# A change to a kernel

A Trainium2 kernel in raw Bass. Each change is traced through the code before it is run; then its result is given, and at the end why.

## The inputs

From the reference program:

~~~python
D_MODEL = 2048
BATCH = 1
SEQ = 512
DEPTH = 1
HEAD_DIM = 64
DIFF_HEADS = D_MODEL // 4 // (2 * HEAD_DIM)
FOX_HEADS = D_MODEL // 4 // HEAD_DIM
NSA_HEADS = D_MODEL // 2 // HEAD_DIM
NSA_GROUPS = 4
NSA_HPG = NSA_HEADS // NSA_GROUPS
CMP_BLOCK = 32
CMP_STRIDE = 16
CMP_HIDDEN = 256
SEL_BLOCK = 64
SEL_TOPK = 16
WINDOW = 512
QBLK = 128
NUM_BUCKETS = 32
MAX_DISTANCE = 128
N_GROUPS = 8
EXPERTS_PER_GROUP = 8
N_EXPERTS = N_GROUPS * EXPERTS_PER_GROUP
TOP_K_EXPERTS = 2
D_EXPERT = D_MODEL // 8
MOE_CHUNK = 128
RMS_EPS = 1e-6
NEG_INF = -1e30
SEL_FORCE = 1e4
D_IN = sum(SPLIT_SIZES)
D_MIX = DIFF_HEADS * 2 * HEAD_DIM + FOX_HEADS * HEAD_DIM + NSA_HEADS * HEAD_DIM
kernel_name = "hybrid_diff_fox_nsa_hmoe"
_drawn_inputs = setup_inputs
def setup_inputs(seed: int = 0) -> dict:
    key = jax.random.key(seed)
    ks = jax.random.split(key, 24)
    def nrm(k, shape, scale):
        return jax.random.normal(k, shape, jnp.float32) * scale
    return {
        "x": nrm(ks[0], (BATCH, SEQ, D_MODEL), 1.0),
        "ln1": 1.0 + nrm(ks[1], (DEPTH, D_MODEL), 0.02),
        "w_in": nrm(ks[2], (DEPTH, D_MODEL, D_IN), D_MODEL ** -0.5),
        "diff_lambda": nrm(ks[3], (DEPTH, 4, HEAD_DIM), 0.1),
        "diff_subln": 1.0 + nrm(ks[4], (DEPTH, 2 * HEAD_DIM), 0.02),
        "fox_bf": 1.0 + 3.0 * jax.random.uniform(ks[5], (DEPTH, FOX_HEADS), jnp.float32),
        "cmp_pos_k": nrm(ks[6], (DEPTH, CMP_BLOCK, HEAD_DIM), 0.1),
        "cmp_w1_k": nrm(ks[7], (DEPTH, CMP_BLOCK * HEAD_DIM, CMP_HIDDEN), (CMP_BLOCK * HEAD_DIM) ** -0.5),
        "cmp_w2_k": nrm(ks[8], (DEPTH, CMP_HIDDEN, HEAD_DIM), CMP_HIDDEN ** -0.5),
        "cmp_pos_v": nrm(ks[9], (DEPTH, CMP_BLOCK, HEAD_DIM), 0.1),
        "cmp_w1_v": nrm(ks[10], (DEPTH, CMP_BLOCK * HEAD_DIM, CMP_HIDDEN), (CMP_BLOCK * HEAD_DIM) ** -0.5),
        "cmp_w2_v": nrm(ks[11], (DEPTH, CMP_HIDDEN, HEAD_DIM), CMP_HIDDEN ** -0.5),
        "t5_table": nrm(ks[12], (NUM_BUCKETS, DIFF_HEADS + NSA_HEADS), 0.5),
        "w_out": nrm(ks[13], (DEPTH, D_MIX, D_MODEL), D_MIX ** -0.5),
        "ln2": 1.0 + nrm(ks[14], (DEPTH, D_MODEL), 0.02),
        "router_group_w": nrm(ks[15], (DEPTH, D_MODEL, N_GROUPS), D_MODEL ** -0.5),
        "router_group_b": nrm(ks[16], (DEPTH, N_GROUPS), 0.01),
        "router_expert_w": nrm(ks[17], (DEPTH, D_MODEL, N_EXPERTS), D_MODEL ** -0.5),
        "router_expert_b": nrm(ks[18], (DEPTH, N_EXPERTS), 0.01),
        "w_gate": nrm(ks[19], (DEPTH, N_EXPERTS, D_MODEL, D_EXPERT), D_MODEL ** -0.5),
        "w_up": nrm(ks[20], (DEPTH, N_EXPERTS, D_MODEL, D_EXPERT), D_MODEL ** -0.5),
        "w_down": nrm(ks[21], (DEPTH, N_EXPERTS, D_EXPERT, D_MODEL), D_EXPERT ** -0.5),
        "ln_f": 1.0 + nrm(ks[22], (D_MODEL,), 0.02),
    }
def setup_inputs(seed=0):
    import zlib
    import numpy as np
    out = dict(_drawn_inputs(seed))
    spreads = {}
    factors = {'diff_lambda': 8.0,
     'diff_subln': 13.616,
     'cmp_pos_k': 42.181,
     'router_group_b': 16.552,
     'router_expert_b': 27.818,
     'ln_f': 7.974,
     'cmp_w1_k': 2.998,
     'cmp_w2_k': 2.75,
     'cmp_pos_v': 4.65,
     'ln2': 5.193}
    for name, (base, spread) in spreads.items():
        noise = np.random.default_rng([zlib.crc32(name.encode()), seed]).standard_normal(out[name].shape)
        drawn = base * np.exp(spread * noise) if base else spread * noise
        out[name] = __import__('jax').numpy.asarray(drawn.astype(out[name].dtype))
    for name, factor in factors.items():
        out[name] = (out[name] * factor).astype(out[name].dtype)
    return out
~~~

## The kernel

This version passes the check below. Parts that the changes do not touch are left out, as marked.

~~~python
import math
from contextlib import ExitStack
import numpy as np
import concourse.bass as bass
from concourse import mybir
F32 = mybir.dt.float32
F32R = mybir.dt.float32r
BF16 = mybir.dt.bfloat16
I32 = mybir.dt.int32
U32 = mybir.dt.uint32
ALU = mybir.AluOpType
ACT = mybir.ActivationFunctionType
# ... lines 13 to 15 left out
T = 512
NT = T // P
KT = D // P
HD = 64
# ... lines 20 to 33 left out
N_GROUPS = 8
PER_GROUP = 8
E_ALL = N_GROUPS * PER_GROUP
D_EXPERT = D // 8
# ... lines 38 to 42 left out
assert min(SEL_TOPK, T // SEL_BLOCK) == T // SEL_BLOCK and WINDOW >= T
_SIZES = (512, 512, 512, 512, 512, 512, FOX_HEADS, 1024, 256, 256, 256, 256, 256, 256, 3 * NSA_HEADS)
(AQ, AK, AV, BQ, BK, BV, BF, CQ, CKC, CVC, CKS, CVS, CKW, CVW, CG) = [sum(_SIZES[:i]) for i in range(15)]
D_IN = sum(_SIZES)
# ... lines 47 to 64 left out
NSA_STEPS = [step for qb in range(NT)
             for step in [("cmp", 0, qb)] + [(kind, pair, qb) for pair in range(2)
# ... lines 67 to 69 left out
assert DIFF_HEADS == UNITS and FOX_HEADS == 2 * UNITS and GROUPS == UNITS
# ... lines 71 to 81 left out
    for g, (kind, u) in enumerate(HEADS):
# ... lines 83 to 92 left out
COLUMNS = column_tiles()
# ... lines 94 to 99 left out
LANDED = [16 * sum(LOADS[i] for i in range(n % RING, n + 1, RING)) for n in range(ALL_WEIGHTS)]
def stagings(n, on_act):
    g, name, _ = COLUMNS[n]
# ... lines 103 to 109 left out
STAGED_A = [sum(stagings(i, True) for i in range(n)) for n in range(ALL_TILES + 1)]
STAGED_V = [sum(stagings(i, False) for i in range(n)) for n in range(ALL_TILES + 1)]
TURNED = [sum(COLUMNS[i][1] in ("misc", "v") for i in range(n)) for n in range(ALL_TILES + 1)]
def fillings():
    out = [([], []) for _ in range(len(ALL))]
    for g in range(len(HEADS) - 1):
        lo, hi = max(START[g] - LOOK, 0), START[g + 1] - LOOK
        slots = [(n, half) for n in range(lo, hi) for half in range(2 if len(STEPS[HEADS[g][0]]) == NT else 1)]
        if len(slots) < 4:
            (n, half), last = slots[0], slots[-1]
            for i in range(FIRST[g + 1], FIRST[g + 2]):
                out[n][half].append((i, 0, KT, False))
                n, half = last
# ... lines 123 to 127 left out
        turns = sum(COLUMNS[i][1] == "v" for i in tiles)
        places, at = len(slots) - turns, 0
        for j, i in enumerate(tiles):
            parts = (j + 1) * places // len(tiles) - j * places // len(tiles)
            assert parts > 0
# ... lines 133 to 140 left out
        assert at == len(slots)
# ... lines 142 to 149 left out
def split_parts():
# ... lines 151 to 157 left out
                ends[tile] = z
    out = {place: [] for place in places}
    for i in range(SPLIT_V, ALL_TILES):
        window = [z for z in range(ends[i - 2] + (2 if COLUMNS[i - 2][1] == "k" else 1), begins[i]) if places[z][0] < NSA0 or places[z][1] == 1]
        window = window[:-1] if len(window) > 3 else window
        for part in range(4):
            out[places[window[part * len(window) // 4]]].append((i, part))
    return out
SPLIT_V = FIRST[9] + 1
SPLITS = split_parts()
OUT_V = ALL_TILES + NT + 1
for a in range(NT + 1):
    for part in range(4):
        step = OUT_FIRST - LOOK * 2 + part if a == 0 else OUT_FIRST + NT * (a - 1) + min(part, 2)
        SPLITS[step, 1].append((ALL_TILES + a, part))
PASSES = T // CAP
PER = PER_GROUP
SLOTS = 6
CHUNKS = 3 * E_ALL
# ... lines 177 to 189 stand in the diff
    return None if n in ONCE else n if n < SLOTS else (n - len(ONCE)) % FAST_SLOTS
def loads_before(n):
    return sum(signals_of(i) for i in range(n) if slot_of(i) == slot_of(n))
def signals_of(n):
    return 4 if any(n in pair for pair in QUARTERED) else 1
# ... lines 195 to 201 stand in the diff
    p = np.arange(P)
    c[:, C_IDENT:C_IDENT + P] = np.eye(P, dtype=np.float32)
    c[:, C_TRI:C_TRI + TRI_W] = p[:, None] <= np.arange(TRI_W)[None, :] - 3 * P
    rel = 2 * P - 1 - np.arange(STRIP)
    half = BUCKETS // 2
    n = np.maximum(rel, 0)
    nf = np.maximum(n, half).astype(np.float32)
    large = half + (np.log(nf / np.float32(half)) / np.float32(math.log(MAX_DISTANCE / half))
                    * np.float32(BUCKETS - half)).astype(np.int32)
    bucket = np.where(n < half, n, np.minimum(large, BUCKETS - 1))
    strip = np.zeros((BUCKETS + 1, STRIP), np.float32)
    seen = rel >= 0
    strip[bucket[seen], np.arange(STRIP)[seen]] += 1.0
    strip[BUCKETS - 1, seen] -= 1.0
    strip[BUCKETS, ~seen] = 1.0
    c[:BUCKETS + 1, C_BUCKET:C_BUCKET + STRIP] = strip
    t = np.arange(T).reshape(NT, P)
    end = CMP_STRIDE * np.arange(CMP_PAD) + CMP_BLOCK - 1
    valid = (end[None, None, :] <= t[:, :, None]) & (np.arange(CMP_PAD) < N_CMP)
# ... lines 221 to 229 left out
class Chain:
    def __init__(self, eng, sem):
        self.eng, self.sem, self.base, self.reg, self.per, self.local = eng, sem, 0, None, 0, 0
    def loop(self, reg, per):
        self.reg, self.per, self.local = reg, per, 0
    def end(self, trips):
        assert self.local == self.per, (self.local, self.per)
# ... lines 237 to 246 left out
class Fence:
    def __init__(self, eng, sem):
        self.eng, self.sem = eng, sem
    def __call__(self, *counts):
        if not all(isinstance(x, int) for x in counts):
# ... lines 252 to 256 left out
VALUES = [sum(step[1] != "cmp" for step in ALL[:n]) for n in range(ALL_STEPS + 1)]
V_COPIES = [sum(step[1] not in ("cmp", "diff") for step in ALL[:n]) for n in range(ALL_STEPS + 1)]
OUTS = [sum(step[1] in ("diff", "fox", "win", "both") for step in ALL[:n]) for n in range(ALL_STEPS + 1)]
def hybrid_block_moe_kernel(nc, x_in, ln1, w_in, diff_lambda, diff_subln, fox_bf, cmp_pos_k, cmp_w1_k,
# ... lines 261 to 263 left out
    with ExitStack() as ctx:
# ... lines 265 to 268 left out
        def sem(name):
            return ctx.enter_context(nc.semaphore(name))
# ... lines 271 to 273 left out
        KB = 256
# ... lines 275 to 316 left out
        chunk = [region(a, D_EXPERT * KT) for a in (AT0 + 12 * KB, AT0 + 28 * KB, AT0 + 44 * KB, X0, X0 + 16 * KB, RING0,
# ... lines 318 to 387 left out
        own_weight = [tiny(1) for _ in range(2)]
# ... lines 389 to 405 left out
        spread = [region(AT0 + 4 * KB + KB // 2 + k * P, P, memory=rounded) for k in range(2)]
        logits = region(AT0 + 4 * KB + KB // 2, NT, N_GROUPS + E_ALL)
        tops = region(AT0 + 5 * KB + 3 * KB // 4, 2, NT, E_ALL)
        top1, top2 = tops[:, 0], tops[:, 1]
        marks = region(AT0 + 7 * KB + 3 * KB // 4, 2, NT, 2 * E_ALL)
        e_log = region(RING0 + 24 * KB, NT, E_ALL)
        cand = region(RING0 + 25 * KB, NT, E_ALL)
        cand2 = region(RING0 + 25 * KB, 2, NT, E_ALL)
        slots1 = region(RING0 + 27 * KB, NT, E_ALL)
        strip_sb = region(AT0 + 4 * KB, STRIP)
        negc_sb = region(AT0 + 6 * KB, T)
        banks = psum("banks", [P, 8, T])
        S = banks[:, 0:4, :].rearrange("p (a b) t -> p a b t", a=2)
        PT = banks[:, 4:6, :]
        O = banks[:, 6, :].rearrange("p (a b c) -> p a b c", a=2, b=2)
        PJ = banks[:, 7, :]
        acc = banks[:, 0:4, :]
        first_banks = (banks[:, 6, :], PJ, banks[:, 2, :], banks[:, 3, :])
        def half_places(g, h):
            return (whole_banks if h or g else first_banks, TURN4)
        RSTD = D_EXPERT + 2 * CAP
        whole_banks = (banks[:, 6, :], PJ, PT[:, 0, :], PT[:, 1, :])
# ... lines 428 to 433 stand in the diff
            return g * 2 * KT if fast(c) else (c * N_GROUPS + g) * KT + N_GROUPS * KT
        def copies_ahead(c, g):
            return g * KT if fast(c) else (c * N_GROUPS + g) * (KT // 2) + N_GROUPS * KT // 2
        def begins_all(c, g):
            return isinstance(c, int) and isinstance(g, int) and g == 0
        unit0 = {FIRST[0] + 1: S[:, 0, 0, :], FIRST[0] + 2: S[:, 1, 0, :]}
        lam_tmp = sb("lam_tmp", [P, 2, HD])
        g_tmp = sb("g_tmp", [P, 6, NT, N_GROUPS])
        r_tmp = sb("r_tmp", [P, 12, NT])
        own_tops = sb("own_tops", [P, 2, NT, PER_GROUP])
        revi = sb("revi", [P, E_ALL])
        tok_m = sb("tok_m", [P, NT])
        rank_f = sb("rank_f", [P, 2, NT])
        group_hot = sb("group_hot", [P, NT, N_GROUPS], BF16)
        chosen = sb("chosen", [P, NT, E_ALL], BF16)
        ones_b = sb("ones_b", [P, P], BF16)
        before_b = sb("before_b", [P, P], BF16)
        ident_in, warm_ready = sem("ident_in"), sem("warm_ready")
        consts_in, smalls_in, w1_in = sem("consts_in"), sem("smalls_in"), sem("w1_in")
# ... lines 453 to 475 left out
        outs_ready, out_done = sem("outs_ready"), sem("out_done")
        diff_ready, diff_turned, diff_high, diff_low = (sem("diff_ready"), sem("diff_turned"), sem("diff_high"),
                                                        sem("diff_low"))
        mix_high, mix_low = sem("mix_high"), sem("mix_low")
        wo_ready, wo_added = sem("wo_ready"), sem("wo_added")
        part_ready, part_added = sem("part_ready"), sem("part_added")
        rw_in, rw_ready = sem("rw_in"), sem("rw_ready")
        row2_sum, rstd2_ready = sem("row2_sum"), sem("rstd2_ready")
        x2_stored, x2_transposed, x2_copied = sem("x2_stored"), sem("x2_transposed"), sem("x2_copied")
        logits_ready, g_max, g_exped, e_diff, e_exped = (sem("logits_ready"), sem("g_max"), sem("g_exped"),
                                                         sem("e_diff"), sem("e_exped"))
        group_ready, cums_ready, row_hot_ready, rows_ready2, idx_ready = (
            sem("group_ready"), sem("cums_ready"), sem("row_hot_ready"), sem("rows_ready2"), sem("idx_ready"))
        chosen_ready, ranks_ready, most_ready = sem("chosen_ready"), sem("ranks_ready"), sem("most_ready")
        slots1_ready, slots_ready, marks_ready, spread_ready = (sem("slots1_ready"), sem("slots_ready"),
                                                                sem("marks_ready"), sem("spread_ready"))
        g_copied, xg_in, out_landed = sem("g_copied"), [sem(f"xg_in{b}") for b in range(2)], sem("out_landed")
        rstd_copied, own_slots, pick_ready, picked = (sem("rstd_copied"), sem("own_slots"),
# ... lines 494 to 500 stand in the diff
        gu_done, silu_done, hid_done = sem("gu_done"), sem("silu_done"), sem("hid_done")
        hid_transposed, hidT_done, down_done = sem("hid_transposed"), sem("hidT_done"), sem("down_done")
        y_a, y_v, spread_built, spread_done = sem("y_a"), sem("y_v"), sem("spread_built"), sem("spread_done")
        acc_added, acc_squared, f_sum, f_ms, f_root, f_rec, f_out = (
            sem("acc_added"), sem("acc_squared"), sem("f_sum"), sem("f_ms"), sem("f_root"), sem("f_rec"), sem("f_out"))
        lnf_in = sem("lnf_in")
        pe_fence, pool_fence = sem("pe_fence"), sem("pool_fence")
        dve_chain = sem("dve_chain")
        w_cols = w_in[0].rearrange("(p k) n -> p k n", k=KT)
        wo_rows = w_out[0].rearrange("(c k p) n -> p c k n", p=P, k=4)
        gate_rows = w_gate[0].rearrange("e (p k) n -> p e (k n)", p=P)
        up_rows = w_up[0].rearrange("e (p k) n -> p e (k n)", p=P)
        down_rows = w_down[0].rearrange("e (p k) n -> p e (k n)", k=2)
        x_rows = x_in[0].rearrange("(t p) d -> p t d", p=P)
        out_rows = out[0]
        def weights_used(eng, n):
            m, j = divmod(n - ALL_TILES - NT, 3)
            if n < ALL_TILES:
# ... lines 519 to 529 left out
        def _(sp):
# ... lines 531 to 544 left out
            assert len(smalls) == N_SMALLS
            def load(n):
# ... lines 547 to 556 left out
            for t in range(NT):
# ... lines 558 to 561 left out
                if t == 1:
                    load(0)
            for n in range(1, RING):
                load(n)
# ... lines 566 to 572 left out
            for n in range(RING, FIRST[0] + 2):
                load(n)
# ... lines 575 to 579 left out
            for n in range(FIRST[0] + 2, FIRST[1] + 3):
                load(n)
# ... lines 582 to 589 left out
            for n in range(FIRST[1] + 3, ALL_TILES):
# ... lines 591 to 594 left out
                load(n)
            sources = (gate_rows, up_rows, down_rows)
            def load_chunk(n):
                e, kind = LOAD_ORDER[n]
                s = slot_of(n)
                sp.dma_start(chunk[s], sources[kind][:, e, :]).then_inc(ex_in[s], 16)
            def load_quarters(pair):
                for k in range(4):
                    part = slice(k * KT // 4 * D_EXPERT, (k + 1) * KT // 4 * D_EXPERT)
                    for n in pair:
                        e, kind = LOAD_ORDER[n]
                        s = slot_of(n)
# ... lines 607 to 611 left out
                        sp.dma_start(chunk[s][:, part], sources[kind][:, e, part]).then_inc(ex_in[s], 16)
            def chunk_used(n):
                e, kind = user_before(n)
                sp.wait_ge(down_done if kind == 2 else gu_done, e + 1)
# ... lines 616 to 619 left out
            for n in range(ALL_TILES, ALL_WEIGHTS):
# ... lines 621 to 627 left out
                if n == ALL_TILES + NT + RING + 1:
# ... lines 629 to 632 left out
                    load_chunk(0)
                if n == ALL_TILES + NT + RING + 4:
                    load_chunk(1)
                    store_x2(0)
                if n == ALL_TILES + NT + RING + 7:
                    store_x2(1)
            store_x2(2)
            sp.wait_ge(wo_ready, NT * NT)
            store_x2(NT - 1)
            for n in range(2, SLOTS):
                load_chunk(n)
            sp.wait_ge(x2_stored, 16 * NT)
            sp.wait_ge(x2_transposed, 4 * NT)
            sp.wait_ge(row2_sum, NT * NT)
            load_chunk(SLOTS + len(ONCE) + 1)
            sp.wait_ge(xg_in[0], 16)
            for k in range(2):
                half = slice(k * KT // 2 * D_EXPERT, (k + 1) * KT // 2 * D_EXPERT)
                e, kind = LOAD_ORDER[ONCE[0]]
                sp.dma_start(second_gate[k], sources[kind][:, e, half]).then_inc(once_in, 16)
            sp.wait_ge(logits_ready, 1)
# ... lines 654 to 676 stand in the diff
                    for b in range(2):
                        e = c * E_ALL + i * 2 + b
                        nxt = bass.ds(i * 2 + (b + 2), 1)
                        sp.wait_ge(gu_done, e + 1)
                        for kind in range(3):
                            if kind == 2:
                                sp.wait_ge(down_done, e + 1)
                            sp.dma_start(chunk[3 * b + kind].rearrange("p (a n) -> p a n", a=1), sources[kind][:, nxt, :])\
                              .then_inc(ex_in[3 * b + kind], 16)
            sp.wait_ge(most_ready, 1)
            most = sp.value_load(most_i[0:1, 0:1], min_val=0, max_val=T)
            with sp.If(most > CAP):
                with sp.Fori(1, PASSES + 1) as c:
                    sp.wait_ge(gu_done, c * E_ALL)
                    sp.wait_ge(down_done, c * E_ALL)
                    for n in range(SLOTS):
                        sp.dma_start(chunk[n], sources[n % 3][:, n // 3, :]).then_inc(ex_in[n], 16)
                    expert_loads(c)
                sp.wait_ge(out_landed, 16 * N_GROUPS * (PASSES + 1))
# ... lines 696 to 698 left out
        def _(pool):
# ... lines 700 to 710 left out
            def gather(c, g, i, b):
                pool.wait_ge(idx_ready, c + 1)
                pool.wait_ge(out_landed, 16 * (c * N_GROUPS + g - 1) if not isinstance(g, int) or g > 0 else 16 * N_GROUPS * c)
# ... lines 714 to 733 left out
            def pool_pass(c):
                gather(c, 0, 0, 0)
                if isinstance(c, int):
# ... lines 737 to 753 left out
        def _(pe):
            mm = nc.tensor.matmul
# ... lines 756 to 768 left out
            def project_half(tokens, lo, hi):
                for k in range(lo, hi):
                    for i, (w, h) in enumerate(((w_high[0], hT_high), (w_low[0], hT_high), (w_high[0], hT_low))):
                        ins = mm(PJ[0:MISC, tokens], w[:, k, 0:MISC], h[:, k, tokens],
# ... lines 773 to 785 left out
            def project(n, out, lo, hi, width=P):
# ... lines 787 to 791 left out
                for k in range(lo, hi):
                    for i, (w, h) in enumerate(((high, hT_high), (low, hT_high), (high, hT_low))):
                        ins = mm(out, w[:, k, 0:width], h[:, k, :], start=k == 0 and i == 0, stop=k == KT - 1 and i == 2)
# ... lines 795 to 812 left out
            mm(Oflat[0:T5_HEADS, 0:STRIP], tab_sb[:], consts[0:BUCKETS + 1, C_BUCKET:C_BUCKET + STRIP],
# ... lines 814 to 825 left out
            for t in range(NT):
                for i in range(t + 1):
                    ins = mm(PT[:, 0, t * FOX_HEADS:(t + 1) * FOX_HEADS], tri[:, 3 * P:4 * P] if i == t else ones,
# ... lines 829 to 833 left out
            for a in range(4):
                kv, half = a // 2, a % 2
                for k in range(KT):
                    ins = mm(H[:, a, :], w1[kv][:, k, half * P:(half + 1) * P],
# ... lines 838 to 846 left out
            for half in range(2):
                ins = mm(Oflat[:, 0:GROUPS * N_CMP], w2k_sb[:, half, :, :].rearrange("p a d -> p (a d)"),
                         gl_h[:, 0, half, :], start=half == 0, stop=half == 1)
            for g in range(GROUPS):
                for half in range(2):
                    ins = mm(Oflat[0:N_CMP, P + g * HD:P + (g + 1) * HD], gl_h[:, 1, half, g * N_CMP:(g + 1) * N_CMP],
# ... lines 853 to 856 left out
            def scores(n):
# ... lines 858 to 864 left out
                for half in range(2):
                    rows = slice(half * HD, (half + 1) * HD)
                    cols = slice(qb * P, (qb + 1) * P)
                    if kind == "cmp":
                        for p2 in range(2):
                            ins = mm(S[:, par, half, p2 * CMP_PAD:(p2 + 1) * CMP_PAD], q[p2][rows, cols],
                                     kcT[rows, u, :], start=True, stop=True)
                    elif kind != "both":
                        W = (qb + 1) * P
                        ins = mm(S[:, par, half, 0:W], q[pr][rows, cols], keys[kind == "win"][rows, 0:W],
                                 start=True, stop=True)
                if kind == "both":
                    W = (qb + 1) * P
                    for win in range(2):
                        for half in range(2):
                            rows = slice(half * HD, (half + 1) * HD)
                            ins = mm(S[:, par, half, win * W:(win + 1) * W], q[pr][rows, cols], keys[win][rows, 0:W],
# ... lines 882 to 897 left out
            def values(n):
# ... lines 899 to 908 left out
                if kind == "diff":
                    for kb in range(qb + 1):
                        ins = mm(O[:, par, 0, :], pT[:, 0, kb * P:(kb + 1) * P], v[:, kb, :],
                                 start=kb == 0, stop=kb == qb)
                else:
                    if kind in ("slc", "both"):
                        mm(O[:, pr, 0, :], vblk[:, u, pr * P:(pr + 1) * P], cmp_pT, start=True, stop=False)
                    blocks = [(part, kb) for part in (("slc", "win") if kind == "both" else (kind,)) for kb in range(qb + 1)]
                    for j, (part, kb) in enumerate(blocks):
                        for half in range(2):
                            rows = slice(half * HD, (half + 1) * HD)
                            cols = {"fox": rows, "slc": slice(0, HD), "win": slice(HD, P)}[part]
                            o = O[rows, par if kind == "fox" else pr, 0, :]
                            ins = mm(o, v[:, kb, cols], pT[:, half, j * P:(j + 1) * P],
                                     start=kind == "fox" and kb == 0, stop=part != "slc" and kb == qb)
# ... lines 924 to 933 left out
            def out_products(out, n, t, first, last):
                c, (w_hi, w_lo) = OUT_LIST[n - ALL_TILES][1], piece(n)
                for i in range(4):
                    for k, (a, b) in enumerate(((mixT_high_r, w_hi), (mixT_high_r, w_lo), (mixT_low_r, w_hi))):
                        ins = mm(out, a[:, 4 * c + i, t * P:(t + 1) * P], b[:, i, :],
                                 start=first and i == 0 and k == 0, stop=last and i == 3 and k == 2)
# ... lines 940 to 959 left out
            for n in range(ALL_STEPS):
# ... lines 961 to 963 left out
                filled = any(lo < hi for _, lo, hi, _ in filling(n, 0))
# ... lines 965 to 1015 left out
            def add_logits(t):
                pe.wait_ge(x2_copied, 4 * t + 4)
                for k in range(KT):
                    ins = mm(PJ[:, t * R:(t + 1) * R], hT[:, k, t * P:(t + 1) * P], rw_sb[:, k, :],
# ... lines 1020 to 1027 left out
            def place_rows(c):
                pe.wait_ge(row_hot_ready, c + 1)
                fence(c)
                for t in range(NT):
                    ins = mm(acc[:, 2, 0:2 * N_GROUPS], row_hot[:, t, :], placed[:, t, :], start=t == 0, stop=t == NT - 1)
                ins.then_inc(rows_ready2, 1)
            def place_slots(c):
                pe.wait_ge(slots1_ready, c + 1)
                fence(c)
                for t in range(NT):
                    ins = mm(acc[:, 0, 0:E_ALL], row_hot[:, t, :], slots1[:, t, :], start=t == 0, stop=t == NT - 1)
                ins.then_inc(slots_ready, 1)
            def place_marks(c):
                pe.wait_ge(marks_ready, c + 1)
                fence(c)
                for j in range(2 * NT):
                    for side in range(2):
                        ins = mm(acc[side * CAP:(side + 1) * CAP, 1, 0:2 * E_ALL], slot_hot[:, j // NT, j % NT, :],
                                 marks[:, j // NT, j % NT, :], start=j == 0, stop=j == 2 * NT - 1)
                ins.then_inc(spread_ready, 1)
            def keep_busy(n):
                for k in range(n):
                    mm(Oflat[:, 0:P], hT[:, k % (KT // 2), 0:P], ident, start=True, stop=True)
            keep_busy(8)
            pe.wait_ge(group_ready, 1)
            for t in range(NT):
                for i in range(t + 1):
                    ins = mm(acc[:, 3, t * N_GROUPS:(t + 1) * N_GROUPS], before_b[:] if i == t else ones_b[:],
                             group_hot[:, i, :], start=i == 0, stop=i == t)
            for i in range(NT):
                ins = mm(acc[:, 3, NT * N_GROUPS:(NT + 1) * N_GROUPS], ones_b[:], group_hot[:, i, :],
# ... lines 1059 to 1064 left out
            for t in range(NT):
                for i in range(t + 1):
                    ins = mm(PT[:, 1, t * E_ALL:(t + 1) * E_ALL], before_b[:] if i == t else ones_b[:],
                             chosen[:, i, :], start=i == 0, stop=i == t)
            for i in range(NT):
                ins = mm(PT[:, 0, 0:E_ALL], ones_b[:], chosen[:, i, :], start=i == 0, stop=i == NT - 1)
# ... lines 1071 to 1074 left out
            def pick_half(g, h):
# ... lines 1076 to 1079 left out
                rows = xg[g % 2].rearrange("r (p k) -> r k p", k=KT)
                for j in range(KT):
# ... lines 1082 to 1091 left out
                    mm(place[turn[j]][:, 0:HALF], rows[:, j, :], slots, start=True, stop=True).then_inc(picked, 1)
            def pick_rows(c, g, i, b, first):
# ... lines 1094 to 1097 left out
                    pe.wait_ge(idx_ready, c + 1)
                pe.wait_ge(xg_in[b], (c * (N_GROUPS // 2) + i) * 16 + 16)
                rows = xg[b].rearrange("r (p k) -> r k p", k=KT)
                for j in range(KT):
                    if j == 0 and not first:
                        pe.wait_ge(hid_done, c * E_ALL + g * PER)
                    if j == 2 and not first:
                        pe.wait_ge(y_v, c * (2 * E_ALL) + (g * (2 * PER) - 2))
                    at = last_user(TURN4, j)
                    if at is not None:
                        pe.wait_ge(xT_v if at % 2 else xT_a, copies_ahead(c, g) + (at // 2 + 1))
                    fence(c, g)
                    mm(place[TURN4[j]], rows[:, j, :], pick, start=True, stop=True).then_inc(picked, 1)
            def chunk_landed(c, g, e8, kind):
                slot = (3 * e8 + kind) % SLOTS
                before = (c - 1) * (CHUNKS // SLOTS) + g * (3 * PER // SLOTS) + (SLOT_LOADS[slot] + (3 * e8 + kind) // SLOTS)
                if isinstance(c, int):
                    n = LOAD_PLACE[g * PER + e8, kind]
                    if n in ONCE:
# ... lines 1117 to 1123 stand in the diff
                return [chunk[slot][:, k * D_EXPERT:(k + 1) * D_EXPERT] for k in range(KT)]
            def spread_result(c, g, e8):
                e = c * E_ALL + g * PER + e8
                pe.wait_ge(spread_built, e + 1)
                if e8 == 0:
                    pe.wait_ge(acc_squared, (c * N_GROUPS + g) * NT)
                for m in range(2):
                    pe.wait_ge(y_v, e * 2 + (m + 1))
                    fence(c, g)
# ... lines 1133 to 1139 stand in the diff
                ins.then_inc(spread_done, 1)
            def gate_up(c, g, e8):
                gate = chunk_landed(c, g, e8, 0)
                up = chunk_landed(c, g, e8, 1)
                place = gu_bank[e8 % 2]
                picks = e8 // (PER // 2) if fast(c) and e8 % (PER // 2) == 0 else None
                done = copies_ahead(c, g) + (picks or 0) * (KT // 2)
                if e8 == 0 and not fast(c):
                    pe.wait_ge(xT_a, done + 8)
                    pe.wait_ge(xT_v, done + 8)
                if picks is not None:
                    i = max(j for j in range(KT) if TURN4[j] == 1)
                    pe.wait_ge(xT_v if i % 2 else xT_a, done + i // 2 + 1)
                fence(c, g)
                if e8 == 0:
                    for i in range(PER):
                        mm(place[0:CAP, RSTD + i * N_GROUPS:RSTD + (i + 1) * N_GROUPS], pick[:, i * CAP:(i + 1) * CAP], row_rstd,
                           start=True, stop=True)
# ... lines 1158 to 1165 stand in the diff
                    if begins_all(c, g) and e8 < len(QUARTERED) and j % 4 == 3 and j < KT - 1:
                        ins.then_inc(quarter_used, 1)
                ins.then_inc(gu_done, 1)
            def turn_hidden(c, g, e8):
                pe.wait_ge(hid_done, c * E_ALL + g * PER + e8 + 1)
                fence(c, g)
                for j in range(2):
                    ins = nc.tensor.transpose(gu_bank[e8 % 2][:, D_EXPERT + j * CAP:D_EXPERT + (j + 1) * CAP],
                                              hid[0:CAP, j:D_EXPERT:2], ident[0:CAP, 0:CAP])
                ins.then_inc(hid_transposed, 1)
            def down_product(c, g, e8):
                e = c * E_ALL + g * PER + e8
                down = chunk_landed(c, g, e8, 2)
                pe.wait_ge(hidT_done, e + 1)
                pe.wait_ge(y_v, e * 2)
                fence(c, g)
                for m in range(2):
                    if ends_all(c, g, e8):
                        pe.wait_ge(tail_in[m], 16)
# ... lines 1185 to 1191 stand in the diff
                ins.then_inc(down_done, 1)
            def finish_expert(c, g, e8, begins):
                before = None if e8 == 0 and begins else (c, g, e8 - 1) if e8 else (c, g - 1, PER - 1)
                if before and ends_all(c, g, e8):
                    spread_result(*before)
                turn_hidden(c, g, e8)
                if before and not ends_all(c, g, e8):
                    spread_result(*before)
# ... lines 1200 to 1206 stand in the diff
                    gate_up(c, g, e8)
                    if begins_all(c, g) and e8 == 0:
                        place_marks(c)
                    if e8:
                        finish_expert(c, g, e8 - 1, begins)
                    elif not begins:
                        finish_expert(c, g - 1, PER - 1, False)
                    if e8 == PER // 2 - 1 and fast(c):
                        pick_half(g, 1)
                if final:
                    finish_expert(c, g, PER - 1, begins)
                    spread_result(c, g, PER - 1)
                elif fast(c):
                    pick_half(g + 1, 0)
                else:
                    pick_rows(c, g + 1, i + b, 1 - b, False)
            pick_half(0, 0)
            for g in range(N_GROUPS):
                group(0, g, g // 2, g % 2, g == 0, g == N_GROUPS - 1)
# ... lines 1226 to 1243 left out
        def _(act):
# ... lines 1245 to 1281 left out
            def take_out(n):
                g, name, _ = COLUMNS[n]
# ... lines 1284 to 1376 left out
            def take_turns(n, half):
                for tile, _, _, turns in filling(n, half):
                    if turns:
                        take_turned(tile)
            def take_outs(n, half):
                for tile, lo, hi, _ in filling(n, half):
# ... lines 1383 to 1390 left out
            def turn_next(n):
                return n < ALL_STEPS and any(turns and lo == KT for _, lo, _, turns in filling(n, 0))
# ... lines 1393 to 1481 left out
            def square_rows(c, g, b):
                done = c * N_GROUPS + g
                for n, q in enumerate(BANK_ORDER):
# ... lines 1485 to 1487 left out
                    fn(acc[:, q, :], xg[b][:, q * T:(q + 1) * T], ACT.Square, accum_out=ss4[:, q:q + 1]).then_inc(acc_squared, 1)
                act.wait_ge(f_ms, done + 1)
                fn(fms, fms, ACT.Sqrt).then_inc(f_root, 1)
            def gate(c, g, e8):
                e = c * E_ALL + g * PER + e8
                place = gu_bank[e8 % 2]
                act.wait_ge(gu_done, e + 1)
                act.wait_ge(hid_done, e)
                if e8 == 0:
                    fn(rstd_of_slot[0:CAP, :], place[0:CAP, RSTD:RSTD + PER * N_GROUPS], ACT.Copy).then_inc(rstd_copied, 1)
                    act.wait_ge(rstd_copied, c * N_GROUPS + g + 1)
                fn(silu[0:CAP, :], place[0:CAP, 0:D_EXPERT], ACT.Silu,
                   scale=rstd_of_slot[0:CAP, bass.ds(e8 * N_GROUPS + g, 1)]).then_inc(silu_done, 1)
                if ends_all(c, g, e8):
                    fn(warm, ident[:, 0:1], ACT.Sqrt)
            def take_result(c, g, e8):
                e = c * E_ALL + g * PER + e8
                act.wait_ge(spread_built, e + 1)
                for m, done in enumerate((half_down, down_done)):
                    act.wait_ge(done, e + 1)
# ... lines 1508 to 1514 stand in the diff
                    gate(c, g, e8)
                    if e8:
                        take_result(c, g, e8 - 1)
                    elif not begins:
                        take_result(c, g - 1, PER - 1)
                    if e8 == 1 and not begins:
                        square_rows(c, g - 1, 1 - b)
                    if e8 == PER // 2 - 1 and fast(c):
                        copy_half(g, 1)
                if final:
                    take_result(c, g, PER - 1)
                    square_rows(c, g, b)
                elif fast(c):
                    copy_half(g + 1, 0)
                else:
                    copy_picked(c, g + 1, False)
            act.wait_ge(e_diff, 1)
            fn(r_tmp[:, 4], r_tmp[:, 3], ACT.Exp).then_inc(e_exped, 1)
# ... lines 1533 to 1550 left out
        def _(dve):
# ... lines 1552 to 1613 left out
            def take_out(n):
                g, name, _ = COLUMNS[n]
# ... lines 1616 to 1737 left out
            def split_quarters(n, half):
                for tile, part in SPLITS[n, half]:
                    if part == 0:
                        dve.wait_ge(w_rounded, tile + 1)
                    ks = slice(4 * part, 4 * part + 4)
                    ins = v.tensor_tensor(w_low[tile % RING][:, ks, :], ring[tile % RING][:, ks, :],
                                          w_high[tile % 2][:, ks, :].bitcast(F32), ALU.subtract)
                    if part == 3:
# ... lines 1746 to 1774 left out
            for n in range(ALL_STEPS):
                ends_k = any(COLUMNS[tile][1] == "k" and lo < hi == KT for tile, lo, hi, _ in filling(n, 0))
# ... lines 1777 to 1850 left out
            link(v.tensor_tensor(g_tmp[:, 5], g_hot, acc[:, 3, 0:NT * N_GROUPS].rearrange("p (t g) -> p t g", t=NT), ALU.mult))
# ... lines 1852 to 1858 left out
            def take_rows(c):
                dve.wait_ge(rows_ready2, c + 1)
                v.tensor_copy(row_rstd, acc[:, 2, N_GROUPS:2 * N_GROUPS])
                v.tensor_scalar(idx_i[:], acc[:, 2, 0:N_GROUPS], float(OUT_OF_RANGE), None, ALU.add).then_inc(idx_ready, 1)
# ... lines 1863 to 1877 left out
            v.tensor_reduce(p_g[:, 1:2], acc[:, 3, NT * N_GROUPS:(NT + 1) * N_GROUPS], AX_X, ALU.max)
# ... lines 1879 to 1888 left out
            link(v.tensor_scalar(slot_of_row, acc[:, 0, 0:E_ALL], -1.0, None, ALU.add))
# ... lines 1890 to 1921 left out
            def take_marks(c):
                dve.wait_ge(spread_ready, c + 1)
                link(v.tensor_scalar(row_of_slot, acc[:, 1, 0:E_ALL], -1.0, None, ALU.add))
                link(v.tensor_copy(weight_of_slot, acc[:, 1, E_ALL:2 * E_ALL]))
            def add_rows(c, g, b):
                done = c * N_GROUPS + g
                dve.wait_ge(first_spread, done + 1)
                for q in BANK_ORDER:
                    if q == BANK_ORDER[2]:
                        dve.wait_ge(spread_done, done * PER + PER)
                    xs = xg[b][:, q * T:(q + 1) * T]
                    v.tensor_tensor(xs, xs, acc[:, q, :], ALU.add).then_inc(acc_added, 1)
# ... lines 1934 to 1939 left out
            def build_spread(c, g, e8):
                at = bass.ds(g * PER + e8, 1)
                v.tensor_copy(own_weight[e8 % 2], weight_of_slot[:, at])
                v.tensor_scalar(spread[e8 % 2], row_iota, row_of_slot[:, at], None, ALU.is_equal).then_inc(spread_built, 1)
# ... lines 1944 to 1952 left out
                    .then_inc(hidT_done, 1)
            def split_result(c, g, e8):
                e = c * E_ALL + g * PER + e8
                for m in range(2):
                    dve.wait_ge(y_a, e * 2 + (m + 1))
                    v.scalar_tensor_tensor(y_low[:, m, :], PT[:, m, :], own_weight[e8 % 2],
                                           y_high[:, m, :].bitcast(F32), ALU.mult, ALU.subtract).then_inc(y_v, 1)
            def last_norm(c, g, b):
                done = c * N_GROUPS + g
                dve.wait_ge(f_root, done + 1)
                v.reciprocal(frstd, fms).then_inc(f_rec, 1)
                if begins_all(c, g):
                    dve.wait_ge(lnf_in, 16)
                dve.wait_ge(f_rec, done + 1)
                v.scalar_tensor_tensor(xg[b], xg[b], frstd, lnf_sb, ALU.mult, ALU.mult).then_inc(f_out, 1)
            def group(c, g, i, b, final, begins):
                for e8 in range(PER):
                    before = None if e8 == 0 and begins else (c, g, e8 - 1) if e8 else (c, g - 1, PER - 1)
                    if begins_all(c, g) and e8 == 0:
# ... lines 1972 to 1978 stand in the diff
                        continue
                    hidden(c, g, e8)
                    if before:
                        build_spread(*before)
                    if e8 == 1 and not begins:
                        add_rows(c, g - 1, 1 - b)
                    if before:
                        split_result(*before)
                    if e8 == 1 and not begins:
                        sum_rows(c, g - 1)
                    if e8 == 2 and not begins:
                        last_norm(c, g - 1, 1 - b)
                    if e8 == PER // 2 - 1 and fast(c):
                        copy_half(g, 1)
                    if not final and e8 == 4:
                        build_pick(c, g + 1)
                if final:
                    copy_hidT(c, g, PER - 1)
                    build_spread(c, g, PER - 1)
# ... lines 1998 to 2010 left out
            with dve.If(most > CAP):
                link(v.tensor_scalar(rowv, grank, float(CAP), None, ALU.add))
                with dve.Fori(1, PASSES + 1) as c:
# ... lines 2014 to 2024 left out
                    link(v.tensor_scalar(slot_of_row, acc[:, 0, 0:E_ALL], -1.0, None, ALU.add))
# ... lines 2026 to 2056 left out
~~~

## The check

Each version is built for the chip and then run in the instruction-level simulator with its race detector on. The run must end, and the outputs must be finite and agree with the reference within bounds. A version can fail by a data race, a semaphore race, a deadlock, NaN or inf, wrong values, a read of memory that it has not written, or a refusal by the build. The simulator fills memory that was never written with NaN and refuses most reads of bytes that still belong to an earlier tile.

## Change 1, to the kernel above

~~~diff
--- before.py
+++ after.py
@@ -177,13 +177,13 @@
 ONCE = (SLOTS,)
 FAST_SLOTS = SLOTS + 2
 HALF = PER // 2 * CAP
-BANK_ORDER = (0, 2, 1, 3)
+BANK_ORDER = (0, 1, 2, 3)
 TURN4 = (0, 1, 2, 3) * 3 + (0, 2, 3, 0)
 def last_user(turn, j):
     return max((i for i in range(j) if turn[i] == turn[j]), default=None)
 assert 2 * CAP == P and CHUNKS % SLOTS == 0 and PER % 2 == 0
-LOAD_ORDER = [(0, 0), (0, 1)] + [load for e in range(1, E_ALL - 1) for load in ((e, 0), (e, 1), (e - 1, 2))]
-LOAD_ORDER += [(E_ALL - 2, 2)] + [(E_ALL - 1, kind) for kind in range(3)]
+LOAD_ORDER = [(0, 0), (0, 1)] + [load for e in range(1, E_ALL - 2) for load in ((e, 0), (e, 1), (e - 1, 2))]
+LOAD_ORDER += [(E_ALL - 3, 2)] + [(e, kind) for e in range(E_ALL - 2, E_ALL) for kind in range(3)]
 LOAD_PLACE = {load: n for n, load in enumerate(LOAD_ORDER)}
 QUARTERED = ((9, 10), (11, 12))
 def slot_of(n):
@@ -195,7 +195,9 @@
 def user_before(n):
     return LOAD_ORDER[max(i for i in range(n) if slot_of(i) == slot_of(n))]
 assert [user_before(n) for pair in QUARTERED for n in pair] == [(e, kind) for e in range(2) for kind in range(2)]
-SLOT_LOADS = [sum(signals_of(i) for i in range(CHUNKS - 3) if slot_of(i) == s) for s in range(FAST_SLOTS)]
+PIECES = (CHUNKS - 6, CHUNKS - 5, CHUNKS - 3, CHUNKS - 2)
+SLOT_LOADS = [sum(signals_of(i) for i in range(CHUNKS - 1) if slot_of(i) == s and i not in PIECES) for s in range(FAST_SLOTS)]
+assert [LOAD_ORDER[n] for n in PIECES] == [(e, kind) for e in range(E_ALL - 2, E_ALL) for kind in range(2)]
 OUT_OF_RANGE = 4096
 def constants():
     c = np.zeros((P, C_ALL), np.float32)
@@ -428,6 +430,8 @@
         gu_bank = (PJ, banks[:, 6, :])
         def ends_all(c, g, e8):
             return isinstance(c, int) and isinstance(g, int) and (g, e8) == (N_GROUPS - 1, PER - 1)
+        def in_pieces(c, g, e8):
+            return isinstance(c, int) and isinstance(g, int) and g == N_GROUPS - 1 and e8 >= PER - 2
         def fast(c):
             return isinstance(c, int)
         def picks_ahead(c, g):
@@ -494,7 +498,8 @@
                                                            sem("pick_ready"), sem("picked"))
         xT_a, xT_v = sem("xT_a"), sem("xT_v")
         ex_in = [sem(f"ex_in{s}") for s in range(FAST_SLOTS)]
-        piece_in, tail_in = [sem(f"piece_in{k}") for k in range(4)], [sem(f"tail_in{m}") for m in range(2)]
+        piece_in = [[sem(f"piece_in{e}_{k}") for k in range(4)] for e in (E_ALL - 2, E_ALL - 1)]
+        tail_in = [sem(f"tail_in{m}") for m in range(2)]
         half_down, first_spread = sem("half_down"), sem("first_spread")
         quarter_used = sem("quarter_used")
         once_in = sem("once_in")
@@ -654,23 +659,28 @@
             load_chunk(SLOTS + len(ONCE))
             for pair in QUARTERED:
                 load_quarters(pair)
-            for n in range(QUARTERED[-1][-1] + 1, CHUNKS - 3):
+            for n in range(QUARTERED[-1][-1] + 1, PIECES[0]):
                 chunk_used(n)
                 load_chunk(n)
                 if n == 15:
                     sp.wait_ge(gu_done, 3)
                     sp.dma_start(lnf_sb, row_to_all(ln_f, 0, D)).then_inc(lnf_in, 16)
-            last = CHUNKS - 3
-            for k in range(4):
-                for kind in range(2):
-                    if k == 0:
-                        chunk_used(last + kind)
+            def load_pieces(pair):
+                for k in range(4):
                     part = slice(k * KT // 4 * D_EXPERT, (k + 1) * KT // 4 * D_EXPERT)
-                    sp.dma_start(chunk[slot_of(last + kind)][:, part], sources[kind][:, E_ALL - 1, part]).then_inc(piece_in[k], 16)
-            chunk_used(last + 2)
+                    for n in pair:
+                        e, kind = LOAD_ORDER[n]
+                        if k == 0:
+                            chunk_used(n)
+                        sp.dma_start(chunk[slot_of(n)][:, part], sources[kind][:, e, part]).then_inc(piece_in[e - E_ALL + 2][k], 16)
+            load_pieces(PIECES[0:2])
+            chunk_used(CHUNKS - 4)
+            load_chunk(CHUNKS - 4)
+            load_pieces(PIECES[2:4])
+            chunk_used(CHUNKS - 1)
             for m in range(2):
-                sp.dma_start(chunk[slot_of(last + 2)].rearrange("p (a m n) -> p a m n", a=4, m=2)[:, :, m, :],
-                             down_rows[:, E_ALL - 1, :].rearrange("p (a m n) -> p a m n", a=4, m=2)[:, :, m, :])\
+                sp.dma_start(chunk[slot_of(CHUNKS - 1)].rearrange("p (j m n) -> p j m n", j=2, m=2)[:, :, m, :],
+                             down_rows[:, E_ALL - 1, :].rearrange("p (j m n) -> p j m n", j=2, m=2)[:, :, m, :])\
                     .then_inc(tail_in[m], 16)
             def expert_loads(c):
                 with sp.Fori(0, E_ALL // 2 - 1) as i:
@@ -1117,7 +1127,7 @@
                         pe.wait_ge(once_in, 32)
                         return [part[:, k * D_EXPERT:(k + 1) * D_EXPERT] for part in second_gate for k in range(KT // 2)]
                     slot, before = slot_of(n), loads_before(n) + signals_of(n) - 1
-                if not ends_all(c, g, e8):
+                if not ends_all(c, g, e8) and not (kind < 2 and in_pieces(c, g, e8)):
                     pe.wait_ge(ex_in[slot], before * 16 + 16)
                 if kind == 2:
                     return chunk[slot].rearrange("p (k n) -> p k n", k=2)
@@ -1133,7 +1143,7 @@
                     for part in (y_high, y_low):
                         for side in range(2):
                             rows = slice(side * CAP, (side + 1) * CAP)
-                            ins = mm(acc[:, 2 * side + m, :], spread[e8 % 2][rows, :], part[rows, m, :],
+                            ins = mm(acc[:, 2 * m + side, :], spread[e8 % 2][rows, :], part[rows, m, :],
                                      start=e8 == 0 and part is y_high, stop=e8 == PER - 1 and part is y_low)
                     if m == 0 and e8 == PER - 1:
                         ins.then_inc(first_spread, 1)
@@ -1158,8 +1168,8 @@
                 for j in range(KT):
                     if picks is not None:
                         pe.wait_ge(xT_v if j % 2 else xT_a, done + j // 2 + 1)
-                    if j % 4 == 0 and ends_all(c, g, e8):
-                        pe.wait_ge(piece_in[j // 4], 32)
+                    if j % 4 == 0 and in_pieces(c, g, e8):
+                        pe.wait_ge(piece_in[e8 - PER + 2][j // 4], 32)
                     x = xT[:, 0 if fast(c) else e8 // 4, j, e8 % 4 * CAP:(e8 % 4 + 1) * CAP]
                     mm(place[0:CAP, 0:D_EXPERT], x, gate[j], start=j == 0, stop=j == KT - 1)
                     ins = mm(place[CAP:2 * CAP, 0:D_EXPERT], x, up[j], start=j == 0, stop=j == KT - 1)
@@ -1185,7 +1195,7 @@
                     for j in range(2):
                         for side in range(2):
                             ins = mm(PT[side * CAP:(side + 1) * CAP, m, :], hidT[:, j, :],
-                                     down[:, j, (2 * side + m) * T:(2 * side + m + 1) * T],
+                                     down[:, j, (2 * m + side) * T:(2 * m + side + 1) * T],
                                      start=j == 0, stop=j == 1)
                     if m == 0:
                         ins.then_inc(half_down, 1)
@@ -1200,7 +1210,7 @@
                 down_product(c, g, e8)
             def group(c, g, i, b, begins, final):
                 for e8 in range(PER):
-                    if ends_all(c, g, e8):
+                    if in_pieces(c, g, e8):
                         finish_expert(c, g, e8 - 1, begins)
                         gate_up(c, g, e8)
                         continue
@@ -1508,7 +1518,7 @@
                     fn(y_high[:, m, :], PT[:, m, :], ACT.Copy, scale=own_weight[e8 % 2]).then_inc(y_a, 1)
             def group(c, g, i, b, begins, final):
                 for e8 in range(PER):
-                    if ends_all(c, g, e8):
+                    if in_pieces(c, g, e8):
                         take_result(c, g, e8 - 1)
                         gate(c, g, e8)
                         continue
@@ -1972,7 +1982,7 @@
                         take_marks(c)
                     if before:
                         copy_hidT(*before)
-                    if ends_all(c, g, e8):
+                    if in_pieces(c, g, e8):
                         build_spread(*before)
                         split_result(*before)
                         hidden(c, g, e8)
~~~

### Trace

1. The hunks, in order:
   - `BANK_ORDER` becomes (0,1,2,3). `LOAD_ORDER` keeps expert 62's three loads together.
   - `PIECES` is new, and `SLOT_LOADS` is counted around it.
   - `in_pieces` is a new predicate.
   - `piece_in` becomes two lists of four semaphores.
   - The SP tail gets `load_pieces`, a plain load of `CHUNKS - 4`, and a new split of the last down chunk.
   - `chunk_landed` skips `ex_in` for kinds 0 and 1 of e8 6 and 7.
   - `spread_result` writes bank `2 * m + side`.
   - `gate_up` waits on `piece_in[e8 - PER + 2]`.
   - `down_product` takes columns `(2 * m + side) * T`.
   - PE, ACT and DVE `group` use the serial order for e8 6 as well as 7.

2. Load order. `range(1, 62)` gives 61 triples, so 2 + 183 + 1 + 6 = 192 = CHUNKS. Index 182 is (61,0), 183 (61,1), 184 (60,2), 185 (61,2), 186 to 188 are (62,0..2), and 189 to 191 are (63,0..2). `PIECES` = (186,187,189,190), as its assert demands. The `QUARTERED` assert uses indices 0 to 12 only: slots 0 to 3 held loads 0 to 3, which are (0,0),(0,1),(1,0),(1,1). It holds.

3. Slots by `(n - len(ONCE)) % FAST_SLOTS`: 185→0, 186→1, 187→2, 188→3, 189→4, 190→5, 191→6. All the late slots are distinct. `user_before` is n-8:
   - 185 waits for (59,1), `gu_done` 60.
   - 186 waits for (58,2), `down_done` 59.
   - 187 waits for (60,0) and 188 for (60,1), `gu_done` 61.
   - 189 waits for (59,2), `down_done` 60.
   - 190 waits for (61,0) and 191 for (61,1), `gu_done` 62.

   Each overwritten chunk has thus been consumed.

4. Can SP wait for work that needs a later load? `gu_done` 62 is expert 61's gate and up, loads 182 and 183, issued earlier. `down_done` 60 needs load 181. PE at e8=6 first runs `finish_expert(c, g, 5)`, whose down weights are load 185, ahead of every piece. At e8=7 it finishes expert 62 with load 188; SP issues that after waiting only for `gu_done` 61. No cycle.

5. Landing counts. Loads 186, 187, 189 and 190 signal `piece_in[e - E_ALL + 2][k]`, which is list 0 for 62 and list 1 for 63. Each semaphore gets two DMAs, 32 in all, and PE waits for 32 with e8-6 = 0 or 1. Full counts are awaited, so the Trainium skill's warning about partial DMA counts (DMA page) is met. A part k covers k*1024 to (k+1)*1024 of 4096 columns, the four j blocks of 256 that follow the wait at `j % 4 == 0`. Right.

6. Does load 188 still get its wait? For e8=6 and kind 2 the condition `not ends_all and not (kind < 2 and ...)` is true, so PE waits on `ex_in[3]` at `loads_before(188)`, plus one, times 16. No piece lies in slot 3, so the count is exact. For the later passes, `SLOT_LOADS` drops the four pieces and 191 (which signals `tail_in`) and includes 188, matching what really increments `ex_in`.

7. Column mapping. `down` is (k n) with k=2, n=2048. `down[:, j, (2m+side)*512 ...]` for m=0 reads columns 0 to 1023. The tail DMA views the 4096-wide row as j=2, m=2, n=1024; block m=0 holds columns 0 to 1023 of each j. Source and destination use one view, so `tail_in[0]` covers exactly what m=0 reads. The product goes to `PT[side rows, m]`, and `spread_result` sends rows `side`, part m, to bank 2m+side, which is the column block q. `add_rows` adds bank q to `xg[b][:, q*T:(q+1)*T]`. Consistent.

8. Does `first_spread` cover the two banks read early? Its increment sits on the last m=0 matmul of e8=7, after banks 0 and 1. `BANK_ORDER[:2]` is (0,1); at q=2 DVE waits for `spread_done`. While DVE reads 0 and 1, PE writes 2 and 3, other banks, so no collision of the kind the skill's PSUM page describes. Each bank still has its own start at e8=0, part `y_high`. The marks in bank 1 at the beginning are read by `take_marks` before `build_spread`, and PE waits for `spread_built` before bank 1. `first_banks` uses banks 2 and 3, whose copies `gate_up` awaits through `xT_a` and `xT_v` first.

9. The serial order at e8=6, expert 62.
   - PE: `turn_hidden(5)`, `spread_result(4)`, `down_product(5)`, `gate_up(6)`.
   - ACT: `take_result(5)`, `gate(6)`.
   - DVE: `copy_hidT(5)`, `build_spread(5)`, `split_result(5)`, `hidden(6)`.

   `take_result(5)` needs `spread_built` and `down_done` 62; these need only DVE's first two items and PE's first three. `split_result(5)` needs ACT's first item. `hidden(6)` needs `gate(6)`, which needs `gate_up(6)`. Every edge points backwards. The next trip repeats it with 6 and 7.

10. Do the two-deep buffers survive?
    - `build_spread(5)` writes `spread[1]`, last read by `spread_result(3)`. PE issued that before `turn_hidden(5)`, and matmuls complete in program order by the skill's TensorE page, so a wait for the transposes covers it. The wait inside `copy_hidT` is in left-out lines.
    - `own_weight[1]` was read by `take_result(3)` and `split_result(3)`; DVE waited on `y_a` for the first, and its own read in `split_result(3)` gives `y_v` of expert 3, which PE awaited in `spread_result(3)` before `turn_hidden(5)`, so the wait for the transposes covers it too.
    - `y_high` is rewritten after `half_down` 62, which follows `spread_result(4)` on PE; that step waited for `y_v` of expert 4, so DVE's read is over too.
    - `gate_up(6)` writes `gu_bank[0]`, whose expert 60 readers precede `hidT_done` 62, awaited in `down_product(5)`.
    - `silu` is guarded by `hid_done` e.

11. What does the early `continue` skip at e8=6? The other branches fire at e8 1, 2, 3 and 4, and `picks` at 0 and 4. None is lost. On PE the final branch runs `finish_expert(7)`, whose `spread_result(6)` comes before `turn_hidden(7)`, after DVE's `split_result(6)` at e8=7.

12. Resources: four more semaphores. The printed ones number about 94 against the 256 on the core, of which some are reserved; the left-out declarations span some twenty lines. No new SBUF. `last` has no printed user left, and `piece_in` is used only in the two altered places.

13. Weighing. The riskiest new access is DVE's early read of banks 0 and 1, closed by the `first_spread` increment after m=0 together with the `2 * m + side` mapping. Next comes the unguarded-looking read of pieces for expert 62, closed by `piece_in[e8 - PER + 2][j // 4]` at 32. No fault was found; the residue lies in left-out lines such as `sum_rows` and the waits in `square_rows`. The forecast is a pass.

Verdict before the run: it passes the check (chance of passing: 90 in 100).

### Result

The version passed the check. It also gave the right result on a Trainium2 chip.

## Why change 1 passed

A near version failed with a semaphore race:

~~~text
SemaphoreRace: PE (I-11282) waits for semaphore $217 piece_in0 >= 32, which can be met by SP (I-638) (incremented it to 16), SP (I-640) (incremented it to 32) and also by SP (I-650) (incremented it to 48), SP (I-652) (incremented it to 64): on hardware the wait may pass after either.
~~~

From that version to this one:

~~~diff
--- before.py
+++ after.py
@@ -499,5 +499,6 @@
         xT_a, xT_v = sem("xT_a"), sem("xT_v")
         ex_in = [sem(f"ex_in{s}") for s in range(FAST_SLOTS)]
-        piece_in, tail_in = [sem(f"piece_in{k}") for k in range(4)], [sem(f"tail_in{m}") for m in range(2)]
+        piece_in = [[sem(f"piece_in{e}_{k}") for k in range(4)] for e in (E_ALL - 2, E_ALL - 1)]
+        tail_in = [sem(f"tail_in{m}") for m in range(2)]
         half_down, first_spread = sem("half_down"), sem("first_spread")
         quarter_used = sem("quarter_used")
@@ -672,5 +673,5 @@
                         if k == 0:
                             chunk_used(n)
-                        sp.dma_start(chunk[slot_of(n)][:, part], sources[kind][:, e, part]).then_inc(piece_in[k], 16)
+                        sp.dma_start(chunk[slot_of(n)][:, part], sources[kind][:, e, part]).then_inc(piece_in[e - E_ALL + 2][k], 16)
             load_pieces(PIECES[0:2])
             chunk_used(CHUNKS - 4)
@@ -1169,5 +1170,5 @@
                         pe.wait_ge(xT_v if j % 2 else xT_a, done + j // 2 + 1)
                     if j % 4 == 0 and in_pieces(c, g, e8):
-                        pe.wait_ge(piece_in[j // 4], 32 * (e8 - PER + 3))
+                        pe.wait_ge(piece_in[e8 - PER + 2][j // 4], 32)
                     x = xT[:, 0 if fast(c) else e8 // 4, j, e8 % 4 * CAP:(e8 % 4 + 1) * CAP]
                     mm(place[0:CAP, 0:D_EXPERT], x, gate[j], start=j == 0, stop=j == KT - 1)
~~~

The change could most easily have broken at the piece semaphores. Two experts now arrive in quarter pieces, and SP does not wait for expert 62's pieces to be used before issuing expert 63's. Its waits there, through `chunk_used`, reach only `gu_done` 61 for load 188, `down_done` 60 for 189 and `gu_done` 62 for 190. Expert 62's gate and up give `gu_done` 63. All four DMAs of one quarter can therefore be in flight together.

The line that holds is `piece_in = [[sem(f"piece_in{e}_{k}") for k in range(4)] for e in (E_ALL - 2, E_ALL - 1)]`. Each semaphore gets two DMAs, 32 in all, and PE waits for 32, the whole count.

The near version shared `piece_in[k]`. The message names its `piece_in0`: PE's wait for 32 could be met by SP I-638 and I-640, or by I-650 and I-652. The first two are likely expert 62's gate and up and the others expert 63's, since each quarter issues gate then up. The rule comes from the message, and the Trainium skill's DMA page agrees: with two DMAs in flight on one semaphore, the later one's early engine completions can fill the count. The kernel before the change also had one `piece_in[k]` per quarter, but only the last expert used it, so 32 was its full count.

The trace in hindsight. The forecast was right. Step 5 decided it: list 0 for expert 62, list 1 for expert 63, "32 in all", and a wait for 32. It did not say that both experts' pieces can be in flight together, and step 13 ranked the bank reads above this.

Step 11 is false in "The other branches fire at e8 1, 2, 3 and 4": `place_marks` and `take_marks` fire at e8 0. The `continue` at 6 and 7 still loses neither.

Step 10 rested partly on the left-out waits of `copy_hidT`, and steps 12 and 13 left unseen lines open. The pass settles these for the simulator's check; the chip run shows only a right result there.

To carry over. When a second group of DMAs gets the piecewise loading of a first, check whether the second group's increments are ordered after the first one's wait or after the increments which that wait counts; if they are ordered after neither, give each group its own semaphore, awaited at its full count.
